# A change to a kernel

A Trainium2 kernel in Tile. Each change is traced through the code before it is run; then its result is given, and at the end why.

## The inputs

From the reference program:

~~~python
D_MODEL = 1024
BATCH = 1
SEQ = 512
DEPTH = 1
GRID_W = 64
CTX_LEN = 256
NA_HEADS = 8
NA_HEAD_DIM = 64
NA_WIDTH = NA_HEADS * NA_HEAD_DIM
NA_KH = 8
NA_KW = 16
NA_QB_W = 16
NA_KB_W = NA_QB_W + NA_KW
NA_NCB = GRID_W // NA_QB_W
HG_HEADS = 4
HG_DK = 128
HG_WIDTH = HG_HEADS * HG_DK
HG_CHUNK = 64
MIX_WIDTH = NA_WIDTH + HG_WIDTH
IN_COLS = 3 * NA_WIDTH + 5 * HG_WIDTH
PEER_HEADS = 8
PEER_NKEYS = 128
PEER_EXPERTS = PEER_NKEYS * PEER_NKEYS
PEER_TOPK = 16
PEER_DQ = 256
PEER_BLOCK = 128
N_MOD = 6
EPS = 1e-6
kernel_name = "hybrid_natten_hgrn2_peer_dit_layer"
_drawn_inputs = setup_inputs
def setup_inputs(seed: int = 0) -> dict:
    key = jax.random.key(seed)
    ks = jax.random.split(key, 18)
    def nrm(k, shape, scale):
        return jax.random.normal(k, shape, jnp.float32) * scale
    return {
        'x': nrm(ks[0], (BATCH, SEQ, D_MODEL), 1.0),
        'c': nrm(ks[1], (BATCH, D_MODEL), 1.0),
        'ctx': nrm(ks[2], (BATCH, CTX_LEN, D_MODEL), 1.0),
        'c_ctx': nrm(ks[3], (D_MODEL,), 1.0),
        'w_mod': nrm(ks[4], (DEPTH, D_MODEL, N_MOD * D_MODEL), 0.5 * D_MODEL ** -0.5),
        'b_mod': nrm(ks[5], (DEPTH, N_MOD * D_MODEL), 0.01),
        'norm1': 1.0 + nrm(ks[6], (DEPTH, D_MODEL), 0.05),
        'norm2': 1.0 + nrm(ks[7], (DEPTH, D_MODEL), 0.05),
        'w_in': nrm(ks[8], (DEPTH, D_MODEL, IN_COLS), D_MODEL ** -0.5),
        'w_out': nrm(ks[9], (DEPTH, MIX_WIDTH, D_MODEL), MIX_WIDTH ** -0.5),
        'na_rpb': nrm(ks[10], (DEPTH, NA_HEADS, 2 * NA_KH - 1, 2 * NA_KW - 1), 0.2),
        'hg_lb': nrm(ks[11], (DEPTH + 1, 2, HG_WIDTH), 1.0),
        'hg_norm': 1.0 + nrm(ks[12], (DEPTH, HG_WIDTH), 0.05),
        'peer_wq': nrm(ks[13], (DEPTH, D_MODEL, PEER_HEADS * PEER_DQ), D_MODEL ** -0.5),
        'peer_keys': nrm(ks[14], (DEPTH, PEER_HEADS, 2, PEER_NKEYS, PEER_DQ // 2), (PEER_DQ // 2) ** -0.5),
        'peer_u': nrm(ks[15], (DEPTH, PEER_EXPERTS, D_MODEL), D_MODEL ** -0.5),
        'peer_v': nrm(ks[16], (DEPTH, PEER_EXPERTS, D_MODEL), PEER_HEADS ** -0.5),
        'norm_f': 1.0 + nrm(ks[17], (D_MODEL,), 0.05),
    }
def setup_inputs(seed=0):
    import zlib
    import numpy as np
    out = dict(_drawn_inputs(seed))
    spreads = {}
    factors = {'ctx': 2.84,
     'b_mod': 5.42,
     'norm1': 5.128,
     'norm2': 18.254,
     'na_rpb': 8.0,
     'hg_lb': 5.21,
     'hg_norm': 6.628}
    for name, (base, spread) in spreads.items():
        noise = np.random.default_rng([zlib.crc32(name.encode()), seed]).standard_normal(out[name].shape)
        drawn = base * np.exp(spread * noise) if base else spread * noise
        out[name] = jnp.asarray(drawn.astype(out[name].dtype))
    for name, factor in factors.items():
        out[name] = (out[name] * factor).astype(out[name].dtype)
    return out
~~~

## The kernel

This version passes the check below. Parts that the changes do not touch are left out, as marked.

~~~python
import itertools
from contextlib import ExitStack
import numpy as np
import concourse.bass as bass
import concourse.tile as tile
from concourse import mybir
from concourse._compat import with_exitstack
from concourse.masks import make_identity
F32 = mybir.dt.float32
F32R = mybir.dt.float32r
F16 = mybir.dt.float16
U32 = mybir.dt.uint32
I32 = mybir.dt.int32
AF = mybir.ActivationFunctionType
ALU = mybir.AluOpType
AX = mybir.AxisListType
PSUM = bass.MemoryType.PSUM
P = 128
D = 1024
KT = D // P
T = 512
TC = 256
NT = T // P
GW = 64
ROWS = T // GW
NAH, NAD = 8, 64
HGH = 4
NL = 7
PH, NK, TOPK = 8, 128, 16
EPS = 1e-6
NEG = -1.0e30
UP = 2.0 ** 62
VBLOCKS = ((0, 1), (2, 3), (4, 5), (6, 7), (1, 4), (3, 6))
WINDOW = ((0, 1), (1, 4), (2, 5), (2, 3))
WTYPE = (0, 1, 1, 2)
def act_tables(tc, name):
    tc.keep_in_program_order(tc.nc.scalar.preload_act_table_set(name))
LN_EXP = "natural_log_exp_and_others"
def split(nc, hi, lo, src, hi_eng=None, lo_eng=None):
    if hi_eng is nc.scalar or hi_eng is None:
        nc.scalar.activation(out=hi, in_=src, func=AF.Copy)
    else:
        hi_eng.tensor_copy(out=hi, in_=src)
    (lo_eng or nc.vector).tensor_tensor(out=lo, in0=src, in1=hi.bitcast(F32), op=ALU.subtract)
def mm3(nc, out, lhs, rhs, n, start=True, stop=True):
    for k in range(n):
        (lh, ll), (rh, rl) = lhs(k), rhs(k)
        nc.tensor.matmul(out=out, lhsT=lh, rhs=rh, start=start and k == 0, stop=False)
        nc.tensor.matmul(out=out, lhsT=lh, rhs=rl, start=False, stop=False)
        nc.tensor.matmul(out=out, lhsT=ll, rhs=rh, start=False, stop=stop and k == n - 1)
def rstd_newton(nc, room, ss, n, eng):
    v, y, t = room
    nc.vector.tensor_scalar(out=v, in0=ss, scalar1=1.0 / n, scalar2=EPS, op0=ALU.mult, op1=ALU.add)
    nc.scalar.activation(out=t, in_=v, func=AF.Ln)
    nc.scalar.activation(out=y, in_=t, func=AF.Exp, scale=-0.5)
    eng.tensor_tensor(out=t, in0=y, in1=y, op=ALU.mult)
    eng.tensor_tensor(out=t, in0=t, in1=v, op=ALU.mult)
    nc.vector.tensor_scalar(out=t, in0=t, scalar1=-0.5, scalar2=1.5, op0=ALU.mult, op1=ALU.add)
    eng.tensor_tensor(out=y, in0=y, in1=t, op=ALU.mult)
    return y
@with_exitstack
def layer(ctx: ExitStack, tc: tile.TileContext, a: dict):
    nc = tc.nc
    const = ctx.enter_context(tc.tile_pool(name="const", bufs=1))
    ident = const.tile([P, P], F32, name="ident")
    make_identity(nc, ident)
    ones = const.tile([P, P], F32, name="ones")
    nc.vector.memset(ones, 1.0)
    cols = const.tile([P, a["cols"].shape[1]], F32, name="cols")
    nc.sync.dma_start(out=cols, in_=a["cols"])
    bmod = cols[:, 0:48]
    n1c, n2c, hgc = cols[:, 48:56], cols[:, 56:64], cols[:, 64:68]
    ccols = cols[:, 68:84].rearrange("p (k c) -> p k c", c=2)
    modx = const.tile([P, 48], F32, name="modx")
    modc = const.tile([P, 16], F32, name="modc")
    s1x = const.tile([P, KT], F32, name="s1x")
    s1c = const.tile([P, KT], F32, name="s1c")
    s2x = const.tile([P, KT], F32, name="s2x")
    proj_pool = tc.tile_pool(name="proj", bufs=1)
    proj = proj_pool.__enter__()
    ff = [proj.tile([P, 4, 512], F32, name=f"ff{d}") for d in range(2)]
    ffc = [proj.tile([P, 2, 512], F32, name=f"ffc{d}") for d in range(2)]
    vi = proj.tile([P, 4, 512], F32, name="vi")
    vic = proj.tile([P, 2, 512], F32, name="vic")
    kna = proj.tile([P, 4, T], F32, name="kna")
    knac = proj.tile([P, 4, TC], F32, name="knac")
    vna = proj.tile([P, 6, 512], F32, name="vna")
    vnac = proj.tile([P, 2, 512], F32, name="vnac")
    qh = proj.tile([P, 4, T], F32, name="qh")
    sg = proj.tile([P, 4, T], F32, name="sg")
    qna = proj.tile([P, 4, T], F32, name="qna")
    dram = ctx.enter_context(tc.tile_pool(name="dram", bufs=1, space=bass.MemoryType.DRAM))
    v_dram = dram.tile([T, 512], F32, name="v_dram")
    input_projection(tc, a, const, ident, ones, cols, bmod, n1c, hgc, ccols, modx, modc, s1x, s1c,
                     ff, ffc, vi, vic, kna, knac, vna, vnac, qh, sg, qna, v_dram)
    right = ExitStack()
    early = right.enter_context(tc.tile_pool(name="early", bufs=2, side="right", reuse_waits="tile"))
    mixp = right.enter_context(tc.tile_pool(name="mixp", bufs=1, side="right", reuse_waits="tile"))
    mix = mixp.tile([P, KT, T], F32, name="mix")
    mixers(tc, a, early, ident, ones, ff, ffc, vi, vic, kna, knac, vna, vnac, qh, sg, qna, mix)
    proj_pool.__exit__(None, None, None)
    h2p = ctx.enter_context(tc.tile_pool(name="h2p", bufs=1, reuse_waits="tile"))
    h2 = [h2p.tile([P, KT, T], F32R, name=f"h2{i}") for i in range(2)]
    hg = h2p.tile([P, D], F32, name="hg")
    xnat = dram.tile([T, D], F32, name="xnat")
    nc.vector.tensor_tensor(out=modx[:, 16:48], in0=modx[:, 16:48], in1=bmod[:, 16:48], op=ALU.add)
    nc.vector.scalar_tensor_tensor(out=s2x, in0=modx[:, 32:40], scalar=1.0, in1=n2c, op0=ALU.add, op1=ALU.mult)
    output_projection(tc, a, ident, ones, modx, s2x, mix, h2, hg, xnat)
    right.close()
    experts(tc, ctx, a, dram, ident, modx, h2, hg, xnat)
def pairs(n):
    return [(x, y) for x in range(n) for y in range(n // (x + 1))]
NEAR, NC_ = len(pairs(8)), len(pairs(TOPK))
WBLK = 32
REP = 4
GSCALE = 2.0 ** 14
ND = NT - 1
GRP = 4
NG = NK // GRP
TD = ND * P
class Retrieval:
    def __init__(self, tc, ctx, a):
        nc = self.nc = tc.nc
        self.tc, self.a = tc, a
        self.pool = lambda c, name, bufs, **kw: c.enter_context(tc.tile_pool(name=name, bufs=bufs, reuse_waits="tile", **kw))
        one = self.pool(ctx, "r1", 1)
        self.top = one.tile([P, NT, PH, TOPK], F32, name="top")
        self.ex = one.tile([P, NT, PH, TOPK], F32, name="ex")
    def top16(self, vals, ids, src):
        nc = self.nc
        rest = self.wk.tile([P, NK], F32, name="rest", bufs=2)[:, 0:src.shape[-1]]
        nc.vector.max(vals[:, 0:8], src)
        nc.vector.max_index(ids[:, 0:8], vals[:, 0:8], src)
        nc.vector.match_replace(rest, vals[:, 0:8], src, -3.0e38)
        nc.vector.max(vals[:, 8:16], rest)
        nc.vector.max_index(ids[:, 8:16], vals[:, 8:16], rest)
    def run(self, h2, step):
        nc, a = self.nc, self.a
        with ExitStack() as ctx:
            w = Weights(self.tc, ctx, a["wq"], WQB, 256)
            wk = self.wk = self.pool(ctx, "rwk", 1)
            ps = self.pool(ctx, "rps", 2, space=PSUM)
            at = wk.tile([P, NC_ + NEAR], F32, name="at")
            nc.scalar.dma_start(out=at, in_=a["at"])
            self.at_all = wk.tile([P, NC_, 8], F16, name="at_all")
            self.at_near = wk.tile([P, NEAR, 8], F16, name="at_near")
            for dst, sl in ((self.at_all, slice(0, NC_)), (self.at_near, slice(NC_, NC_ + NEAR))):
                nc.gpsimd.tensor_copy(out=dst, in_=at[:, sl][:, :, None].to_broadcast(list(dst.shape)))
            ranking = iter(())
            cols = []
            def load(p):
                if p < PH:
                    w.load(p, pin=p > 0)
                    cols.append([w.col(c) for c in range(2)])
            load(0)
            for p in range(PH):
                keys = wk.tile([P, 2, NK], F32, name="keys", bufs=2)
                nc.sync.dma_start(out=keys, in_=a["keys"][:, 2 * p:2 * p + 2])
                s = wk.tile([P, 2, NT, NK], F32, name="score", bufs=2)
                for c in range(2):
                    qp = ps.tile([P, T], F32, name="qp")
                    mm3(nc, qp, cols[p][c], lambda k: tuple(t[:, k] for t in h2), KT)
                    q = wk.tile([P, T], F32, name="q", bufs=2)
                    nc.scalar.activation(out=q, in_=qp, func=AF.Copy)
                    sp = ps.tile([P, NT, NK], F32, name="sp")
                    for m in range(NT):
                        nc.tensor.matmul(out=sp[:, m], lhsT=q[:, m * P:(m + 1) * P], rhs=keys[:, c], start=True, stop=True)
                    if c:
                        load(p + 1)
                    nc.scalar.activation(out=s[:, c], in_=sp, func=AF.Copy)
                if p < PH - 1:
                    step()
                if p % 2 == 0:
                    val = wk.tile([P, NT, 2, 2, TOPK], F32, name="val", bufs=2)
                    idx = wk.tile([P, NT, 2, 2, TOPK], U32, name="idx", bufs=2)
                for m in range(NT):
                    for c in range(2):
                        self.top16(val[:, m, p % 2, c], idx[:, m, p % 2, c], s[:, c, m])
                        next(ranking, None)
                if p % 2:
                    for _ in ranking:
                        pass
                    rows = lambda t: t.rearrange("p m h c k -> p (m h) c k")
                    ranking = self.rank(p - 1, rows(val), rows(idx))
            for _ in ranking:
                pass
    def add_pairs(self, eng, dst, src, n):
        x = at = 0
        while x < n:
            ny = n // (x + 1)
            nx = sum(1 for u in range(x, n) if n // (u + 1) == ny)
            shape = [P, src.shape[1], nx, ny]
            eng.tensor_tensor(out=dst[:, :, at:at + nx * ny].rearrange("p r (x y) -> p r x y", y=ny),
                              in0=src[:, :, 0, x:x + nx][:, :, :, None].to_broadcast(shape),
                              in1=src[:, :, 1, 0:ny][:, :, None, :].to_broadcast(shape), op=ALU.add)
            x, at = x + nx, at + nx * ny
    def rank(self, p, val, idx):
        nc, wk, R = self.nc, self.wk, 2 * NT
        idf = wk.tile([P, R, 2, TOPK], F32, name="idf")
        nc.gpsimd.tensor_scalar(out=idf[:, :, 0], in0=idx[:, :, 0], scalar1=float(NK), scalar2=None, op0=ALU.mult)
        nc.gpsimd.tensor_copy(out=idf[:, :, 1], in_=idx[:, :, 1])
        cand = wk.tile([P, R, NC_], F32, name="cand")
        cide = wk.tile([P, R, NC_], F32, name="cide")
        near = wk.tile([P, R, NEAR], F32, name="near")
        self.add_pairs(nc.vector, cand, val, TOPK)
        yield
        self.add_pairs(nc.gpsimd, near, idf, 8)
        self.add_pairs(nc.gpsimd, cide, idf, TOPK)
        pos = wk.tile([P, R, TOPK], U32, name="pos")
        posf = wk.tile([P, R, TOPK], F16, name="posf")
        sums = [0] * R
        for r in range(R):
            self.top16(self.top[:, r // 2, p + r % 2], pos[:, r], cand[:, r])
            if r % 2:
                yield
        nc.vector.tensor_copy(out=posf, in_=pos)
        late = None
        for r in range(0, R, 2):
            hits = []
            for k0, n, at, e in ((0, NEAR, self.at_near, near), (8, NC_, self.at_all, cide)):
                shape = [P, 2, n, 8]
                hot = wk.tile(shape, F16, name=f"hot{k0}")
                hit = wk.tile(shape, F32, name=f"hit{k0}", bufs=2)
                sl = slice(k0, k0 + 8)
                nc.vector.tensor_tensor(out=hot, in0=at[:, None].to_broadcast(shape),
                                        in1=posf[:, r:r + 2, sl][:, :, None, :].to_broadcast(shape), op=ALU.is_equal)
                eng = nc.vector if p == PH - 2 and (r // 2, k0) in LASTV else nc.gpsimd
                eng.tensor_tensor(out=hit, in0=hot, in1=e[:, r:r + 2][:, :, :, None].to_broadcast(shape), op=ALU.mult)
                hits.append((self.ex[:, r // 2, p:p + 2, sl], hit))
            yield
            for out, hit in late or ():
                nc.vector.tensor_reduce(out=out, in_=hit.rearrange("p h n k -> p h k n"), axis=AX.X, op=ALU.add)
            late = hits
        yield
        for out, hit in late:
            nc.vector.tensor_reduce(out=out, in_=hit.rearrange("p h n k -> p h k n"), axis=AX.X, op=ALU.add)
    def softmax(self, wk):
        nc = self.nc
        top = self.top.rearrange("p m h k -> p (m h) k")
        sm = wk.tile([P, NT * PH], F32, name="sm")
        bc = lambda t: t.to_broadcast([P, NT * PH, TOPK])
        mx = wk.tile([P, NT * PH], F32, name="mx")
        nc.vector.tensor_copy(out=mx, in_=top[:, :, 0])
        nc.vector.tensor_tensor(out=top, in0=top, in1=bc(mx[:, :, None]), op=ALU.subtract)
        nc.scalar.activation(out=top, in_=top, func=AF.Exp)
        nc.vector.tensor_reduce(out=sm, in_=top, axis=AX.X, op=ALU.add)
        nc.vector.reciprocal(out=sm, in_=sm)
        nc.vector.tensor_tensor(out=top, in0=top, in1=bc(sm[:, :, None]), op=ALU.mult)
    def slots(self, m, wk, ps, ident, eT, gw):
        nc = self.nc
        flat = lambda t: t[:, m].rearrange("p h k -> p (h k)")
        sl = slice(m * P, (m + 1) * P)
        eu, ru = (wk.tile([P, P], U32, name=n) for n in ("eu", "ru"))
        rc = wk.tile([P, 2, P], F32, name="rc")
        nc.vector.tensor_copy(out=eu, in_=flat(self.ex))
        t = ps.tile([P, 3, P], F32, name="et", bufs=1)
        for i, (op, imm) in enumerate(((ALU.logical_shift_right, 7), (ALU.bitwise_and, NK - 1))):
            nc.vector.tensor_scalar(out=ru, in0=eu, scalar1=imm, scalar2=None, op0=op)
            nc.vector.tensor_copy(out=rc[:, i], in_=ru)
            nc.tensor.transpose(out=t[:, i], in_=rc[:, i], identity=ident)
        nc.tensor.transpose(out=t[:, 2], in_=flat(self.top), identity=ident)
        times = lambda x: x[:, :, None].to_broadcast([P, P, REP])
        for i in range(2):
            nc.scalar.activation(out=eT[:, i, sl], in_=times(t[:, i]), func=AF.Copy)
        nc.scalar.activation(out=gw[:, 0, sl], in_=times(t[:, 2]), func=AF.Copy, scale=GSCALE)
        nc.vector.scalar_tensor_tensor(out=gw[:, 1, sl], in0=times(t[:, 2]), scalar=GSCALE, in1=gw[:, 0, sl], op0=ALU.mult, op1=ALU.subtract)
class Routing:
    NB, DB = 4, 8
    def __init__(self, tc, ctx, a, ps, eT, g, W):
        nc = self.nc = tc.nc
        pool = lambda name, bufs, **kw: ctx.enter_context(tc.tile_pool(name=name, bufs=bufs, reuse_waits="tile", **kw))
        self.wk, self.st, self.ps = pool("wwk", 3), pool("wst", 2), ps
        self.eT, self.g, self.W = eT, g, W
        raw = self.st.tile([P, NK, WBLK], F32, name="stage").rearrange("p i t -> p (i t)")[:, 0:NK]
        nc.scalar.dma_start(out=raw, in_=a["iota"])
        self.iota = self.wk.tile([P, self.DB, NK], F16, name="iota16", bufs=1)
        nc.vector.tensor_copy(out=self.iota, in_=raw[:, None].to_broadcast([P, self.DB, NK]))
    def block(self, b):
        nc, NB, DB = self.nc, self.NB, self.DB
        stage = self.st.tile([P, NK, WBLK], F32, name="stage")
        runs = lambda x: x.rearrange("p t (n r) -> p t n r", r=REP)
        for g in range(0, WBLK, DB):
            at = b * WBLK + g
            hot, hg = (self.wk.tile([P, 2, DB, NK], F16, name=n) for n in ("hot", "hg"))
            some = lambda x, i: x[:, i, at:at + DB][:, :, None].to_broadcast([P, DB, NK // REP, REP])
            for i in range(2):
                nc.vector.tensor_tensor(out=runs(hot[:, i]), in0=runs(self.iota), in1=some(self.eT, i), op=ALU.is_equal)
            for i in range(2):
                nc.vector.tensor_tensor(out=runs(hg[:, i]), in0=runs(hot[:, 0]), in1=some(self.g, i), op=ALU.mult)
            for h in range(0, DB, NB):
                o = self.ps.tile([P, NB, NK], F32, name="wo")
                for t in range(NB):
                    for i in range(2):
                        nc.tensor.matmul(out=o[:, t], lhsT=hot[:, 1, h + t], rhs=hg[:, i, h + t], start=(i == 0), stop=(i == 1))
                nc.scalar.activation(out=stage[:, :, g + h:g + h + NB].rearrange("p i t -> p t i"), in_=o, func=AF.Copy,
                                     scale=1.0 / GSCALE)
        nc.sync.dma_start(out=self.W[:, :, b].rearrange("g j x -> j g x"), in_=stage.rearrange("j (g i) t -> j g (i t)", i=GRP))
class Activations:
    def __init__(self, tc, ctx, a, h2, ring, ps, dram):
        self.dram, self.spill, self.keep = dram, {}, AHEAD - 2
        self.nc, self.a, self.h2, self.ring, self.ps, self.ub = tc.nc, a, h2, ring, ps, 3
        pool = lambda name, bufs: ctx.enter_context(tc.tile_pool(name=name, bufs=bufs, reuse_waits="tile"))
        self.raw, self.sp = pool("uraw", 2), pool("usp", UBUFS)
        self.done, self.n = {}, 0
        self.lo = [tc.nc.gpsimd]
    def fetch(self, q):
        if q in self.spill:
            t = self.done[q] = self.ring.tile([P, 2, TD], F32, name="act")
            self.nc.sync.dma_start(out=t, in_=self.spill[q])
    def step(self):
        nc, i = self.nc, self.n
        if i == NK:
            return
        self.n += 1
        q, r = divmod(i, 2)
        if r == 0:
            self.pair = self.raw.tile([P, 2, KT, P], F32, name="uraw")
            nc.sync.dma_start(out=self.pair, in_=self.a["uT"][q])
            self.act = self.ring.tile([P, 2, TD], F32, name="act")
        hi = self.sp.tile([P, KT, P], F32R, name="uhi")
        lo = self.sp.tile([P, KT, P], F32R, name="ulo")
        split(nc, hi, lo, self.pair[:, r], lo_eng=self.lo[i % len(self.lo)])
        o = self.ps.tile([P, TD], F32, name="ua", bufs=self.ub)
        hh, hl = (t[:, :, 0:TD] for t in self.h2)
        for k in range(KT):
            nc.tensor.matmul(out=o, lhsT=hi[:, k], rhs=hh[:, k], start=(k == 0), stop=False)
            nc.tensor.matmul(out=o, lhsT=hi[:, k], rhs=hl[:, k], start=False, stop=False)
        for k in range(KT):
            nc.tensor.matmul(out=o, lhsT=lo[:, k], rhs=hh[:, k], start=False, stop=(k == KT - 1))
        nc.scalar.activation(out=self.act[:, r], in_=o, func=AF.Gelu)
        if r == 0:
            return
        if q < self.keep:
            self.done[q] = self.act
            return
        d = self.spill[q] = self.dram.tile([P, 2, TD], F32, name=f"act_{q}")
        nc.scalar.dma_start(out=d, in_=self.act)
def gathered(tc, a, pool, gp, idx, weight, h, acc):
    nc = tc.nc
    dots = pool.tile([P, P], F32, name="dots")
    def rows(src, s):
        t = gp.tile([P, D], F32, name="rows")
        tc.keep_in_program_order(nc.gpsimd.indirect_dma_start(
            out=t[:], out_offset=None, in_=a[src], in_offset=bass.IndirectOffsetOnAxis(ap=idx[:, s:s + 1], axis=0)))
        return t
    def dot(t, s):
        tc.keep_in_program_order(nc.vector.tensor_tensor_reduce(
            out=t, in0=t, in1=h, op0=ALU.mult, op1=ALU.add, scale=1.0, scalar=0.0, accum_out=dots[:, s:s + 1]))
    def gelu(sl):
        tc.keep_in_program_order(nc.scalar.activation(out=dots[:, sl], in_=dots[:, sl], func=AF.Gelu))
        nc.vector.tensor_tensor(out=dots[:, sl], in0=dots[:, sl], in1=weight[:, sl], op=ALU.mult)
    def axpy(t, s):
        if s == 0:
            tc.keep_in_program_order(nc.vector.tensor_scalar(
                out=acc, in0=t, scalar1=dots[:, 0:1], scalar2=None, op0=ALU.mult))
        else:
            tc.keep_in_program_order(nc.vector.scalar_tensor_tensor(
                out=acc, in0=t, scalar=dots[:, s:s + 1], in1=acc, op0=ALU.mult, op1=ALU.add))
    queue = []
    for n in range(2 * P + GLAG):
        if n in (P // 2 + LATE, P + LATE):
            gelu(slice(n - LATE - P // 2, n - LATE))
        if len(queue) == GLAG or n >= 2 * P:
            use, t, s = queue.pop(0)
            use(t, s)
        if n < 2 * P:
            s = n % P
            queue.append((dot, rows("u", s), s) if n < P else (axpy, rows("v", s), s))
        yield
GLAG = 6
LATE = 6
LASTV = ((0, 0), (0, 8), (2, 0), (2, 8))
WQB = 8
AHEAD, UBUFS = 9, 3
RSTEPS, WSTEPS = 3, 3
GAPS = (4, 4)
GMIX, GEND = 3.5, 123
def experts(tc, ctx, a, dram, ident, modx, h2, hg, xnat):
    nc = tc.nc
    pool = lambda c, name, bufs, **kw: c.enter_context(tc.tile_pool(name=name, bufs=bufs, reuse_waits="tile", **kw))
    keep = pool(ctx, "pkeep", 1)
    ring = pool(ctx, "ring", AHEAD)
    wctx = ExitStack()
    ups = pool(wctx, "ups", 1, space=PSUM)
    gate_dram = dram.tile([1, D], F32, name="gate_dram")
    nc.sync.dma_start(out=gate_dram.rearrange("o (k p) -> p (o k)", p=P), in_=modx[:, 40:48])
    W = dram.tile([NG, NK, TD // WBLK, GRP * WBLK], F32, name="W")
    idx = keep.tile([P, P], I32, name="gidx")
    weight = keep.tile([P, P], F32, name="gweight")
    gacc = keep.tile([P, D], F32, name="gacc")
    uctx = ExitStack()
    up = Activations(tc, uctx, a, h2, ring, ups, dram)
    def steps(n):
        for _ in range(n):
            up.step()
    with ExitStack() as c2:
        c2.enter_context(tc.using_default_side("right"))
        ret = Retrieval(tc, c2, a)
        ret.run(h2, lambda: steps(RSTEPS))
        steps(GAPS[0])
        for g in range(2):
            sl = hg[:, g * 512:(g + 1) * 512]
            t = ups.tile([P, 4, P], F32, name="ut")
            for k in range(4):
                nc.tensor.transpose(out=t[:, k], in_=sl[:, k * P:(k + 1) * P], identity=ident)
            nc.scalar.activation(out=sl, in_=t.rearrange("p k d -> p (k d)"), func=AF.Copy)
        one = pool(c2, "w1", 1)
        eT = one.tile([P, 2, TD, REP], F16, name="eT")
        gw = one.tile([P, 2, TD, REP], F16, name="gw")
        ps = pool(c2, "wps", 2, space=PSUM)
        rt = Routing(tc, c2, a, ps, eT, gw, W)
        ret.softmax(one)
        for m in range(ND):
            ret.slots(m, one, ps, ident, eT, gw)
        nc.vector.tensor_copy(out=idx, in_=ret.ex[:, ND].rearrange("p h k -> p (h k)"))
        nc.gpsimd.tensor_copy(out=weight, in_=ret.top[:, ND].rearrange("p h k -> p (h k)"))
        for b in range(TD // WBLK):
            steps(WSTEPS)
            rt.block(b)
        steps(GAPS[1] + up.n % 2)
    wctx.close()
    up.ps = pool(ctx, "ups", 1, space=PSUM)
    up.ub = 2
    with ExitStack() as c2:
        c2.enter_context(tc.using_default_side("right"))
        vp = pool(c2, "vp", 2)
        gather = gathered(tc, a, keep, pool(c2, "grows", GLAG + 2), idx, weight, hg, gacc)
        def more(n):
            for _ in range(n):
                next(gather, None)
        vps = pool(c2, "vps", 1, space=PSUM)
        acc = [vps.tile([P, D], F32, name=f"acc{m}") for m in range(ND)]
        tail = None
        up.lo, up.keep = [nc.vector, nc.gpsimd], NK
        lead = 2 * (AHEAD - 1)
        plain = max(0, up.n - lead)
        rate = (2 * P + GLAG) / (plain + GMIX * (NK - lead - plain) + GEND - NK + lead)
        due = 0.0
        for q in range(AHEAD):
            up.fetch(q)
        for c in range(NK):
            g, i = divmod(c, GRP)
            if i == 0:
                w = vp.tile([P, TD // WBLK, GRP, WBLK], F32, name="w")
                nc.sync.dma_start(out=w.rearrange("j b i t -> j (b i t)"), in_=W[g].rearrange("j b x -> j (b x)"))
            if i % 2 == 0:
                q = c // 2
                up.fetch(q + AHEAD)
                raw = vp.tile([P, 2, D], F32, name="vraw")
                nc.sync.dma_start(out=raw, in_=a["vP"][q])
                wp = w[:, :, i:i + 2]
                rows = lambda t: t.rearrange("j i (b t) -> j b i t", t=WBLK)
                nc.gpsimd.tensor_tensor(out=wp, in0=wp, op=ALU.mult, in1=rows(up.done[q]))
                wh = vp.tile([P, 2, TD], F32R, name="wh")
                wl = vp.tile([P, 2, TD], F32R, name="wl")
                split(nc, rows(wh), rows(wl), wp)
                vs = []
            vh = vp.tile([P, D], F32R, name="vhi", bufs=3)
            vl = vp.tile([P, D], F32R, name="vlo", bufs=3)
            split(nc, vh, vl, raw[:, i % 2])
            vs.append((i % 2, vh, vl))
            mixed = up.n < min(NK, c + lead)
            due += rate * (GMIX if mixed else 1)
            more(int(due))
            due -= int(due)
            if mixed:
                up.step()
            last = c == NK - 1
            if c == NK - 2:
                continue
            for m in range(ND):
                sl = slice(m * P, (m + 1) * P)
                for r, vh, vl in vs:
                    for x, y in ((wh, vh), (wh, vl), (wl, vh)):
                        for d in range(2):
                            nc.tensor.matmul(out=acc[m][:, d * 512:(d + 1) * 512], lhsT=x[:, r, sl], rhs=y[:, d * 512:(d + 1) * 512],
                                             start=(c == 0 and y is vh and x is wh),
                                             stop=(last and r == 1 and x is wl))
            vs = []
            if up.n == NK and tail is None:
                uctx.close()
                tail = pool(uctx, "tail", 2, side="left")
                ends = final_rows(a, nc, tail, gate_dram)
                xs = [tail.tile([P, D], F32, name=f"tx{m}", bufs=1) for m in range(NT)]
                for m in range(NT):
                    nc.sync.dma_start(out=xs[m], in_=xnat[m * P:(m + 1) * P])
                act_tables(tc, LN_EXP)
        more(2 * P + GLAG)
        for m in (ND, *range(ND)):
            finish(nc, a, tail, ends, xs[m], gacc if m == ND else acc[m], m)
    uctx.close()
def final_rows(a, nc, pool, gate_dram):
    rows = [pool.tile([P, D], F32, name=n, bufs=1) for n in ("gate", "nf")]
    for t, src in zip(rows, (gate_dram, a["nf"])):
        nc.gpsimd.dma_start(out=t, in_=src.broadcast_to([P, D]))
    return rows
def finish(nc, a, pool, rows, x, acc, m):
    gate, nf = rows
    sq = pool.tile([P, D], F32, name="tsq")
    v, y, t = (pool.tile([P, 1], F32, name=n) for n in ("tv", "ty", "tt"))
    nc.vector.tensor_tensor(out=sq, in0=acc, in1=gate, op=ALU.mult)
    nc.vector.tensor_tensor(out=x, in0=x, in1=sq, op=ALU.add)
    nc.scalar.activation(out=sq, in_=x, func=AF.Square, accum_out=v)
    nc.vector.tensor_scalar(out=v, in0=v, scalar1=1.0 / D, scalar2=EPS, op0=ALU.mult, op1=ALU.add)
    nc.scalar.activation(out=t, in_=v, func=AF.Ln)
    nc.scalar.activation(out=y, in_=t, func=AF.Exp, scale=-0.5)
    nc.vector.tensor_tensor(out=t, in0=y, in1=y, op=ALU.mult)
    nc.vector.tensor_tensor(out=t, in0=t, in1=v, op=ALU.mult)
    nc.vector.tensor_scalar(out=t, in0=t, scalar1=-0.5, scalar2=1.5, op0=ALU.mult, op1=ALU.add)
    nc.vector.tensor_tensor(out=y, in0=y, in1=t, op=ALU.mult)
    nc.vector.scalar_tensor_tensor(out=x, in0=x, scalar=y, in1=nf, op0=ALU.mult, op1=ALU.mult)
    nc.sync.dma_start(out=a["out"][m * P:(m + 1) * P], in_=x)
class Weights:
    def __init__(self, tc, ctx, src, bufs, n=512):
        self.tc, self.nc, self.src, self.n = tc, tc.nc, src, n
        self.raw = ctx.enter_context(tc.tile_pool(name="wraw", bufs=2, reuse_waits="tile"))
        self.ring = ctx.enter_context(tc.tile_pool(name="wsp", bufs=bufs, reuse_waits="tile"))
    def load(self, b, pin=False, lo_eng=None):
        nc, self.pieces = self.nc, []
        lo_eng = lo_eng or nc.vector
        for q in range(4):
            raw = self.raw.tile([P, 2, self.n], F32, name="raw")
            nc.sync.dma_start(out=raw, in_=self.src[b, :, 2 * q:2 * q + 2])
            hi = self.ring.tile([P, 2, self.n], F32R, name="whi")
            lo = self.ring.tile([P, 2, self.n], F32R, name="wlo")
            copy = nc.scalar.activation(out=hi, in_=raw, func=AF.Copy)
            if pin:
                self.tc.keep_in_program_order(copy)
            lo_eng.tensor_tensor(out=lo, in0=raw, in1=hi.bitcast(F32), op=ALU.subtract)
            self.pieces.append((hi, lo))
        return self
    def col(self, ct):
        pieces = self.pieces
        return lambda k: tuple(t[:, k % 2, ct * P:(ct + 1) * P] for t in pieces[k // 2])
    def full(self):
        pieces = self.pieces
        return lambda k: tuple(t[:, k % 2] for t in pieces[k // 2])
def output_projection(tc, a, ident, ones, modx, s2x, mix, h2, hg, xnat):
    nc = tc.nc
    with ExitStack() as ctx:
        ctx.enter_context(tc.using_default_side("right"))
        w = Weights(tc, ctx, a["w_out"], 5)
        xp = ctx.enter_context(tc.tile_pool(name="xp2", bufs=1, reuse_waits="tile"))
        wk = ctx.enter_context(tc.tile_pool(name="owk", bufs=2, reuse_waits="tile"))
        ps = ctx.enter_context(tc.tile_pool(name="ops", bufs=3, space=PSUM, reuse_waits="tile"))
        xT = xp.tile([P, KT, T], F32, name="xT2")
        ss = ps.tile([P, T], F32, name="oss", bufs=1)
        ms = [xp.tile([P, KT, T], F32R, name=f"ms{i}") for i in range(2)]
        w.load(0)
        nc.sync.dma_start(out=xT, in_=a["xT"])
        for k in range(KT):
            split(nc, ms[0][:, k], ms[1][:, k], mix[:, k])
        for ct in range(KT):
            if ct == 4:
                w.load(1)
            o = ps.tile([P, T], F32, name="oo")
            mm3(nc, o, w.col(ct % 4), lambda k: tuple(t[:, k] for t in ms), KT)
            nc.vector.scalar_tensor_tensor(out=xT[:, ct], in0=o, scalar=modx[:, 16 + ct:17 + ct], in1=xT[:, ct],
                                           op0=ALU.mult, op1=ALU.add)
            sq = (xp if ct == 0 else wk).tile([P, T], F32, name="sq0" if ct == 0 else "sq")
# ... lines 561 to 567 left out
        y = rstd_newton(nc, [xp.tile([P, T], F32, name=f"rs{i}") for i in range(3)], ss, D, nc.vector)
        for m in range(NT):
            for g in range(2):
                t = ps.tile([P, 4, P], F32, name="ot", bufs=2)
                for k in range(4):
                    nc.tensor.transpose(out=t[:, k], in_=xT[:, 4 * g + k, m * P:(m + 1) * P], identity=ident)
                xn = wk.tile([P, 512], F32, name="xn")
                nc.scalar.activation(out=xn, in_=t.rearrange("p k d -> p (k d)"), func=AF.Copy)
                nc.scalar.dma_start(out=xnat[m * P:(m + 1) * P, g * 512:(g + 1) * 512], in_=xn)
        for k in range(KT):
            h = wk.tile([P, T], F32, name="h", bufs=4)
            (nc.gpsimd if k in HMUL else nc.vector).tensor_tensor(out=h, in0=xT[:, k], in1=y, op=ALU.mult)
            nc.scalar.activation(out=h, in_=h, func=AF.Identity, scale=s2x[:, k:k + 1], bias=modx[:, 24 + k:25 + k])
            split(nc, h2[0][:, k], h2[1][:, k], h, hi_eng=nc.scalar if k in HHI else nc.vector, lo_eng=nc.gpsimd if k in HLO else nc.vector)
            nc.gpsimd.tensor_copy(out=hg[:, k * P:(k + 1) * P], in_=h[:, T - P:])
HMUL, HHI, HLO = (4, 6), (2, 4, 6), (1, 3, 5)
def mixers(tc, a, wk0, ident, ones, ff, ffc, vi, vic, kna, knac, vna, vnac, qh, sg, qna, mix):
    nc = tc.nc
    with ExitStack() as ctx:
        ctx.enter_context(tc.using_default_side("right"))
        pool = lambda name, bufs, **kw: ctx.enter_context(tc.tile_pool(name=name, bufs=bufs, reuse_waits="tile", **kw))
        cst = pool("mcst", 1)
        wk = pool("mwk", 2)
        gp = pool("mpg", 3, space=PSUM)
        ps = pool("mps", 2, space=PSUM)
        tree = [cst.tile([P, (NL + 1) * P], F32R, name=f"tree{d}") for d in range(2)]
        after = [wk0.tile([P, P], F32R, name=f"after{d}", bufs=1) for d in range(2)]
        total = wk0.tile([P, 2], F32R, name="total", bufs=1)
        masks = cst.tile([P, 2 * NL, P // 2], U32, name="masks")
        amat = [cst.tile([P, HGH, P], F32, name=f"amat{c}") for c in range(4)]
        wmask = cst.tile([P, 3, 256], F32, name="wmask")
        nc.sync.dma_start(out=wmask, in_=a["wmask"])
        def window_bias(h):
            bias = wk.tile([P, 3, 256], F32, name="bias", bufs=1)
            nc.sync.dma_start(out=bias, in_=a["bias"][h])
            (nc.gpsimd if h else nc.vector).tensor_tensor(out=bias, in0=bias, in1=wmask, op=ALU.add)
            return bias
# ... lines 605 to 611 left out
        def log_f(f):
            t = wk0.tile([P, 512], F32, name="lft")
            g = wk0.tile([P, 512], F32, name="lfg")
            hi = wk0.tile([P, 512], F32R, name="lfh")
            lo = wk0.tile([P, 512], F32R, name="lfl")
            nc.vector.tensor_scalar(out=t, in0=f, scalar1=UP, scalar2=1.0, op0=ALU.mult, op1=ALU.min)
            nc.vector.tensor_scalar(out=g, in0=f, scalar1=1.0 / UP, scalar2=None, op0=ALU.max)
            nc.scalar.activation(out=t, in_=t, func=AF.Ln)
            nc.scalar.activation(out=g, in_=g, func=AF.Ln)
            nc.vector.tensor_tensor(out=g, in0=g, in1=t, op=ALU.add)
            split(nc, hi, lo, g, hi_eng=nc.vector, lo_eng=nc.vector)
            return hi, lo
        def decayed_keys(d, f, hi, lo):
            e = gp.tile([P, 512], F32, name="G")
            nc.tensor.matmul(out=e, lhsT=after[d], rhs=hi, start=True, stop=False)
            nc.tensor.matmul(out=e, lhsT=after[d], rhs=lo, start=False, stop=True)
            x = wk0.tile([P, 512], F32, name="kx", bufs=1)
            nc.scalar.activation(out=x, in_=e, func=AF.Exp)
            kd = wk0.tile([P, 512], F32, name="kd")
            nc.vector.scalar_tensor_tensor(out=kd, in0=f, scalar=1.0, in1=x, op0=ALU.subtract, op1=ALU.mult)
            return kd
        def new_state(d, kd, v, dec, old):
            u = gp.tile([P, HGH, P], F32, name="G")
# ... lines 635 to 637 left out
            s = wk0.tile([P, HGH, P], F32, name=f"state{d}")
# ... lines 639 to 645 left out
        def ctx_state(d, m, hi, lo, s):
            dec = None
            if s is not None:
                t = gp.tile([P, HGH, 2], F32, name="G")
                for h in range(HGH):
                    for i, x in enumerate((hi, lo)):
                        nc.tensor.matmul(out=t[:, h], lhsT=x[:, h * P:(h + 1) * P], rhs=total,
                                         start=(i == 0), stop=(i == 1))
                de = wk0.tile([P, HGH, 2], F32, name="de")
                nc.scalar.activation(out=de, in_=t, func=AF.Exp)
                dec = [de[:, h, 0:1] for h in range(HGH)]
            return new_state(d, decayed_keys(d, ffc[d][:, m], hi, lo), vic[:, m], dec, s)
        def hg_decays(d, c, hi, lo, first, last):
            f = ff[d][:, c]
            def k_transposed(src, bias):
                kp = gp.tile([P, HGH, P], F32, name="G")
                for h in range(HGH):
                    nc.tensor.transpose(out=kp[:, h], in_=src[:, h * P:(h + 1) * P], identity=ident)
                k = wk.tile([P, HGH, P], F32, name="kT", bufs=1)
                nc.scalar.activation(out=k, in_=kp, func=AF.Identity, scale=-1.0, bias=bias)
                return k
            q = qh[:, :, c * P:(c + 1) * P]
            if first:
                fs = wk0.tile([P, 512], F32, name="kx", bufs=1)
                nc.gpsimd.tensor_tensor(out=fs, in0=ff[0][:, c], in1=ff[1][:, c], op=ALU.add)
                k = k_transposed(fs, 2.0)
                g = gp.tile([P, HGH, P], F32, name="G")
# ... lines 673 to 676 left out
            qk = wk.tile([P, NL + 1, HGH, P], F32, name="qk")
            end = P - 1 if d == 0 else 0
            dec = wk.tile([P, HGH], F32, name="dec")
            for g in range(2):
                for h in range(HGH):
                    e = ps.tile([P, 512], F32, name="E")
# ... lines 683 to 697 left out
        def hg_levels(d, c, qk, levels):
            for l in levels:
                g = gp.tile([P, HGH, P], F32, name="G")
                for h in range(HGH):
                    nc.tensor.matmul(out=g[:, h], lhsT=qk[:, l, h], rhs=qk[:, l, h], start=True, stop=True)
                later = lambda t: t.rearrange("p h (b x t) -> p h b x t", x=2, t=1 << l)[:, :, :, 1 - d]
                mask = masks[:, d * NL + l].rearrange("p (b t) -> p b t", t=1 << l)[:, None]
                nc.vector.copy_predicated(later(amat[c]), mask.to_broadcast([P, HGH, 64 >> l, 1 << l]), later(g))
        def hg_read(d, c, state, qk, dec, kd, first):
            o = gp.tile([P, HGH, P], F32, name="G")
# ... lines 708 to 718 left out
        def hg_out(c):
            o = oacc[c].rearrange("p h t -> p (h t)")
            sq = wk0.tile([P, 512], F32, name="kx", bufs=1)
            nc.scalar.activation(out=sq, in_=o, func=AF.Square)
            ss = gp.tile([P, 512], F32, name="G")
            nc.tensor.matmul(out=ss, lhsT=ones, rhs=sq, start=True, stop=True)
            y = rstd_newton(nc, [wk0.tile([P, 512], F32, name=x) for x in ("lft", "lfg", "kd")], ss, P, nc.vector)
            nc.vector.tensor_tensor(out=y, in0=y, in1=o, op=ALU.mult)
            y = y.rearrange("p (h t) -> p h t", h=HGH)
            sl = slice(c * P, (c + 1) * P)
            nc.vector.tensor_tensor(out=mix[:, 4:8, sl], in0=y, in1=sg[:, :, sl], op=ALU.mult)
        def na_scores(h, cb):
# ... lines 731 to 736 left out
            s = ps.tile([P, 512], F32, name="S")
# ... lines 738 to 742 left out
            m = wk.tile([P, 1], F32, name="nm")
            z = wk.tile([P, 1], F32, name="nz")
            nc.vector.tensor_reduce(out=m, in_=s, axis=AX.X, op=ALU.max, negate=True)
            p = wk.tile([P, 512], F32, name="np")
            nc.scalar.activation(out=p, in_=s, func=AF.Exp, bias=m, accum_out=z)
            return h, cb, p, z
        def na_values(h, cb, p, z):
# ... lines 750 to 752 left out
            pt = ps.tile([P, 4, P], F32, name="T", bufs=1)
            for i in range(4):
                nc.tensor.transpose(out=pt[:, i], in_=p[:, i * P:(i + 1) * P], identity=ident)
            pT = wk.tile([P, 4, P], F32, name="npT")
            nc.scalar.activation(out=pT, in_=pt, func=AF.Copy)
            o = gp.tile([P, P], F32, name="G")
# ... lines 759 to 766 left out
        def na():
            if todo:
                pending.append(na_scores(*todo.pop(0)))
            if pending:
                na_values(*pending.pop(0))
# ... lines 772 to 796 left out
def input_projection(tc, a, const, ident, ones, cols, bmod, n1c, hgc, ccols, modx, modc, s1x, s1c,
                     ff, ffc, vi, vic, kna, knac, vna, vnac, qh, sg, qna, v_dram):
    nc = tc.nc
    with ExitStack() as ctx:
        ctx.enter_context(tc.using_default_side("right"))
        pool = lambda name, bufs, **kw: ctx.enter_context(tc.tile_pool(name=name, bufs=bufs, reuse_waits="tile", **kw))
        hc_p = pool("hc", 1)
        hc = [hc_p.tile([P, KT, TC], F32R, name=f"hc{i}") for i in range(2)]
# ... lines 805 to 807 left out
        hx = [hx_p.tile([P, KT, T], F32R, name=f"hx{i}") for i in range(2)]
        w = Weights(tc, ctx, a["w_in"], 5)
        pp = pool("pps", 5, space=PSUM, side="left")
        bank = lambda shape: pp.tile(shape, F32, name="pj")
# ... lines 812 to 817 left out
        sc = lbp.tile([P, KT, 2], F32, name="sc")
# ... lines 819 to 827 left out
        lb = lbp.tile([P, 2, 512], F32, name="lb")
        omlb = lbp.tile([P, 2, 512], F32, name="omlb")
        wms = itertools.cycle([t[:, i:i + 2] for t in (vi, *ff) for i in (0, 2)] + [vna[:, 4:6], *ffc])
        hs = itertools.cycle([vna[:, j] for j in range(4)])
        def mod_columns(g):
            mps = bank([2, 512])
            for h in range(4):
                wm = next(wms)
                nc.sync.dma_start(out=wm, in_=a["wmA"][g, :, 2 * h:2 * h + 2])
                for k in range(2):
                    nc.tensor.matmul(out=mps, lhsT=sc[:, 2 * h + k], rhs=wm[:, k],
                                     start=(h == 0 and k == 0), stop=(h == 3 and k == 1))
            mrow = ev.tile([P, 512], F32, name="ev")[0:2]
            nc.scalar.activation(out=mrow, in_=mps, func=AF.Copy)
            return mrow
        def mod_rows(j):
            wm = flat(next(wms))
            nc.sync.dma_start(out=wm, in_=a["wmB"][j - 4 * MODG])
            for out, t, md in ((flat(qna)[:, 0:D], crows[0], modx), (wm, crows[1], modc)):
                nc.vector.tensor_tensor_reduce(out=out, in0=wm, in1=t, op0=ALU.mult, op1=ALU.add, scale=1.0,
                                               scalar=0.0, accum_out=md[:, j:j + 1])
        def normalise(src, n):
            sums = [kna[:, 2, 0:n], kna[:, 3, 0:n]]
            for k in range(KT):
                i = k // 4
                sq = sums[i] if k % 4 == 0 else next(hs)[:, 0:n]
                nc.scalar.activation(out=sq, in_=src(k), func=AF.Square)
                if k % 4:
# ... lines 856 to 863 left out
        def hidden(src, n, s1, md, dst):
            for k in range(KT):
                h = next(hs)[:, 0:n]
                nc.scalar.activation(out=h, in_=src(k), func=AF.Identity,
                                     scale=s1[:, k:k + 1], bias=md[:, k:k + 1])
                split(nc, dst[0][:, k], dst[1][:, k], h, hi_eng=nc.vector, lo_eng=nc.vector if n == T else nc.gpsimd)
        mrows = [mod_columns(0)]
        norm = normalise(xT, T)
        next(norm)
        lower_bound(nc, lbp, bank, ident, cols[:, 84:100], lb, omlb)
        for j in range(4 * MODG, 16):
            mod_rows(j)
        next(norm, None)
        mrows.append(mod_columns(1))
        mrows.append(mod_columns(2))
        nc.sync.dma_start(out=flat(qna), in_=a["cT"])
        w.load(0, pin=True, lo_eng=nc.gpsimd)
        cn = normalise(cT, TC)
        next(cn)
        next(cn, None)
        mcol = bank([P, MODG * 4, 2])
        for j in range(4 * MODG):
# ... lines 886 to 893 left out
        def gates(b):
            for j in range(8 * b - 16, 8 * b - 8) if 2 <= b < 6 else ():
                wm = next(rows)
                tc.keep_in_program_order(nc.gpsimd.dma_start(out=wm, in_=a["wmB"][16 - 4 * MODG + j]))
                tc.keep_in_program_order(nc.vector.tensor_tensor_reduce(
                    out=wm, in0=wm, in1=crow, op0=ALU.mult, op1=ALU.add, scale=1.0, scalar=0.0,
                    accum_out=modx[:, 16 + j:17 + j]))
        def load(b):
            if b:
                w.load(b, pin=b == 1)
            gates(b - 1)
            return w
        def tok(hh, m):
            return lambda k: tuple(t[:, k, m * P:(m + 1) * P] for t in hh)
        def nat(w, k_outer=False):
            rhs = w.full()
            if k_outer:
                bs = [bank([P, 512]) for _ in range(4)]
                for k in range(KT):
                    for m in range(4):
                        mm3(nc, bs[m], lambda _: tok(hx, m)(k), lambda _: rhs(k), 1, k == 0, k == KT - 1)
                yield from enumerate(bs)
            for m in range(4 if k_outer else 0, 6):
                ps_ = bank([P, 512])
                mm3(nc, ps_, tok(hx, m) if m < 4 else tok(hc, m - 4), rhs, KT)
                yield m, ps_
        def tr(w):
            for ct in range(4):
                ps_ = bank([P, 512])
                mm3(nc, ps_, w.col(ct), lambda k: tuple(t[:, k] for t in hx), KT)
                yield ct, ps_
        for d in range(2):
            for m, ps_ in nat(load(d), d == 0):
                s = ev.tile([P, 512], F32, name="ev")
# ... lines 928 to 932 left out
        nc.gpsimd.tensor_copy(out=crow, in_=crows[0])
        rows = itertools.cycle([row0] + [flat(sg[:, 2 * j:2 * j + 2]) for j in range(2)])
        for m, ps_ in nat(load(2)):
            nc.scalar.activation(out=vi[:, m] if m < 4 else vic[:, m - 4], in_=ps_, func=AF.Copy)
        for ct, ps_ in tr(load(3)):
            s = ev.tile([P, 512], F32, name="ev")
# ... lines 939 to 941 left out
        for m in range(2):
            ps_ = bank([P, 512])
            mm3(nc, ps_, tok(hc, m), w4.full(), KT)
            kn = ev.tile([P, 512], F32, name="ev")
# ... lines 946 to 955 left out
        for m, ps_ in nat(load(5)):
# ... lines 957 to 959 left out
            vn = ev.tile([P, 512], F32, name="ev")
# ... lines 961 to 966 left out
        for ct, ps_ in tr(load(6)):
            s = ev.tile([P, 512], F32, name="ev")
# ... lines 969 to 976 left out
MODG = 3
def lower_bound(nc, pool, bank, ident, z, lb, omlb):
    t = [pool.tile([P, 8], F32, name=f"lb{i}") for i in range(5)]
# ... lines 980 to 995 left out
def hg_constants():
# ... lines 997 to 1000 left out
    for l in range(NL):
        mid = (x >> (l + 1) << (l + 1)) + (1 << l)
        right = x >= mid
        tree[0, :, l] = np.where(right, (j >= mid) & (j <= x), (j > x) & (j < mid))
        tree[1, :, l] = np.where(right, (j >= mid) & (j < x), (j >= x) & (j < mid))
        m = (j >> (l + 1) == x >> (l + 1)) & (j < mid) & right
        masks[l], masks[NL + l] = m[:, right[0]], m.T[:, ~right[0]]
    tree[0, :, NL], tree[1, :, NL] = j <= x, j >= x
    after = np.stack([j > x, j < x]).astype(np.float32)
    return tree.reshape(2, P, -1), after, np.ascontiguousarray(masks.transpose(1, 0, 2))
def window_bias(rpb):
    r, c = (v.reshape(P, 1) for v in np.divmod(np.arange(P), 16))
    bias, mask = [], []
    for qc0, w0, order in ((0, 0, (0, 1, 2, 3)), (16, 8, (1, 2, 0, 3)), (48, 32, (0, 1, 2, 3))):
        b, rk, ck = (v.reshape(1, 256) for v in np.unravel_index(np.arange(256), (4, 8, 8)))
        kc = w0 + np.array(order)[b] * 8 + ck
        qc = qc0 + c
        start = np.clip(qc - 8, 0, GW - 16)
        bias.append(rpb[:, rk - r + 7, np.clip(kc - qc + 15, 0, 30)])
        mask.append(np.where((kc >= start) & (kc < start + 16), 0.0, NEG))
    return np.ascontiguousarray(np.stack(bias, 2)), np.stack(mask, 1).astype(np.float32)
def layout(x, c, ctx, c_ctx, w_mod, b_mod, norm1, norm2, w_in, w_out, na_rpb, hg_lb, hg_norm,
# ... lines 1023 to 1038 left out
    o["wq"] = wtile(peer_wq[0], 256)
    o["keys"] = f(peer_keys[0].reshape(2 * PH, NK, P).transpose(2, 0, 1))
    o["iota"] = f(np.broadcast_to(np.arange(NK, dtype=np.float32), (P, NK)))
    far = pairs(TOPK)
    o["at"] = f(np.broadcast_to(np.array([*range(NC_), *(far.index(t) for t in pairs(8))], np.float32), (P, NC_ + NEAR)))
    o["uT"] = f(peer_u[0].reshape(NK // 2, 2, P, KT, P).transpose(0, 4, 1, 3, 2))
    o["vP"] = f(peer_v[0].reshape(NK // 2, 2, P, D).transpose(0, 2, 1, 3))
    o["u"] = f(peer_u[0])
    o["v"] = f(peer_v[0])
# ... lines 1048 to 1051 left out
def kernel(**inputs):
    import concourse.bacc as bacc
    from concourse.bass_utils import run_bass_kernel_spmd
    nc = bacc.Bacc("TRN2", target_bir_lowering=False, num_devices=1)
    arrays = layout(**{k: np.asarray(v) for k, v in inputs.items()})
    aps = {n: nc.dram_tensor(n, t.shape, mybir.dt.from_np(t.dtype), kind="ExternalInput").ap() for n, t in arrays.items()}
    aps["out"] = nc.dram_tensor("out", (T, D), F32, kind="ExternalOutput").ap()
    with tile.TileContext(nc) as tc:
        layer(tc, aps)
    r = run_bass_kernel_spmd(nc, [arrays], core_ids=[0])
    return r.results[0]["out"].reshape(1, T, D)
~~~

## The check

Each version is built for the chip and then run in the instruction-level simulator with its race detector on. The run must end, and the outputs must be finite and agree with the reference within bounds. A version can fail by a data race, a semaphore race, a deadlock, NaN or inf, wrong values, a read of memory that it has not written, or a refusal by the build. The simulator fills memory that was never written with NaN and refuses most reads of bytes that still belong to an earlier tile. Tile gives a tile its slot at its first write; tiles of one tag take their slots in the order in which the code first writes them, while other ready work may be reordered; a deadlock over slots is found when the kernel is built. The race detector takes semaphore waits and drains, with what follows from them, as order. Queue order serves between TensorE's matmuls and transposes, except in the row-tile case below; on another engine it does not order a compute instruction's write after an earlier compute instruction's read, whatever the distance. It also counts as data races, when nothing orders them, two engines on one PSUM bank and 32-partition quadrant, reads included; two matmuls from different row tiles of one tiling mode into one bank and quadrant; and two Pool instructions in which different Q7 cores both read or both write the same 16 partitions, the cores being counted from each operand's start partition. A wait on an engine's compute instruction covers its earlier compute instructions. Most reads of SBUF or PSUM bytes last written under another tensor's name are refused, padding included.

## Change 1, to the kernel above

~~~diff
--- before.py
+++ after.py
@@ -367,13 +367,14 @@
             s = n % P
             queue.append((dot, rows("u", s), s) if n < P else (axpy, rows("v", s), s))
         yield
-GLAG = 6
+GLAG = 5
 LATE = 6
 LASTV = ((0, 0), (0, 8), (2, 0), (2, 8))
 WQB = 8
 AHEAD, UBUFS = 9, 3
 RSTEPS, WSTEPS = 3, 3
 GAPS = (4, 4)
+WGATHER = 3
 GMIX, GEND = 3.5, 123
 def experts(tc, ctx, a, dram, ident, modx, h2, hg, xnat):
     nc = tc.nc
@@ -393,9 +394,10 @@
     def steps(n):
         for _ in range(n):
             up.step()
+    right = ExitStack()
     with ExitStack() as c2:
         c2.enter_context(tc.using_default_side("right"))
-        ret = Retrieval(tc, c2, a)
+        ret = Retrieval(tc, right, a)
         ret.run(h2, lambda: steps(RSTEPS))
         steps(GAPS[0])
         for g in range(2):
@@ -404,6 +406,12 @@
             for k in range(4):
                 nc.tensor.transpose(out=t[:, k], in_=sl[:, k * P:(k + 1) * P], identity=ident)
             nc.scalar.activation(out=sl, in_=t.rearrange("p k d -> p (k d)"), func=AF.Copy)
+        gather = gathered(tc, a, keep, pool(right, "grows", GLAG + 2), idx, weight, hg, gacc)
+        slots = itertools.count()
+        def more(n):
+            for _ in range(n):
+                next(slots)
+                next(gather, None)
         one = pool(c2, "w1", 1)
         eT = one.tile([P, 2, TD, REP], F16, name="eT")
         gw = one.tile([P, 2, TD, REP], F16, name="gw")
@@ -417,6 +425,8 @@
         for b in range(TD // WBLK):
             steps(WSTEPS)
             rt.block(b)
+            if b:
+                more(WGATHER)
         steps(GAPS[1] + up.n % 2)
     wctx.close()
     up.ps = pool(ctx, "ups", 1, space=PSUM)
@@ -424,17 +434,13 @@
     with ExitStack() as c2:
         c2.enter_context(tc.using_default_side("right"))
         vp = pool(c2, "vp", 2)
-        gather = gathered(tc, a, keep, pool(c2, "grows", GLAG + 2), idx, weight, hg, gacc)
-        def more(n):
-            for _ in range(n):
-                next(gather, None)
         vps = pool(c2, "vps", 1, space=PSUM)
         acc = [vps.tile([P, D], F32, name=f"acc{m}") for m in range(ND)]
         tail = None
         up.lo, up.keep = [nc.vector, nc.gpsimd], NK
         lead = 2 * (AHEAD - 1)
         plain = max(0, up.n - lead)
-        rate = (2 * P + GLAG) / (plain + GMIX * (NK - lead - plain) + GEND - NK + lead)
+        rate = (2 * P + GLAG - next(slots)) / (plain + GMIX * (NK - lead - plain) + GEND - NK + lead)
         due = 0.0
         for q in range(AHEAD):
             up.fetch(q)
@@ -488,6 +494,7 @@
         more(2 * P + GLAG)
         for m in (ND, *range(ND)):
             finish(nc, a, tail, ends, xs[m], gacc if m == ND else acc[m], m)
+    right.close()
     uctx.close()
 def final_rows(a, nc, pool, gate_dram):
     rows = [pool.tile([P, D], F32, name=n, bufs=1) for n in ("gate", "nf")]
~~~

### Trace

1. The hunks, in order.
   - `GLAG = 6` becomes 5: queue depth in `gathered`, and buffer count `GLAG + 2` of pool `grows`, now 7 slots of [128, 1024] F32 (tag `rows`).
   - `WGATHER = 3` is new.
   - A stack `right` is opened before `c2`, and `Retrieval(tc, right, a)` puts pool `r1` (`top`, `ex`) in it.
   - The gather generator, `grows`, a counter `slots` and `more` are created after the `hg` transposes and before pool `w1`.
   - After `rt.block(b)` with b > 0, `more(WGATHER)` runs.
   - The old creation of `grows` in the second `c2` goes, and `rate` subtracts `next(slots)`.
   - `right.close()` follows the second `c2`. No PSUM tag changes.

2. `GLAG = 5` against the queue. For n = 0 to 4 the queue fills. At n = 5 `len(queue) == GLAG` pops entry 0, then entry 5 is appended. Entry e is popped at n = e + 5. `LATE` stays 6, so the first `gelu` comes at n = 70 with slice(0, 64). Entry 63 was popped at n = 68, so `dots[:, 63]` is written before it. The second comes at n = 134, slice(64, 128), and entry 127 was popped at n = 132. `axpy` entry 128 (s = 0) is popped at n = 133 and reads `dots[:, 0]`, gelued at 70. `axpy` s = 64 is popped at n = 197, after the gelu at 134. The end, n = 256 to 260, pops the last five entries: `n in range(2 * P + GLAG)` gives 261 trips. The counts agree.

3. Slots of `rows`. At most five tiles wait in the queue and one is in use, against 7 buffers. Each `rows` call writes a tile in code order, and each tile is released by its `dot` or `axpy`, which does not wait on any later gather. No cycle arises.

4. Are the operands of the early gathers written? `gathered` is a generator, so its body starts at the first `next`, in `more(3)` after block b = 1. By then the code has traced `ret.softmax(one)`, `nc.vector.tensor_copy(out=idx, ...)` and `nc.gpsimd.tensor_copy(out=weight, ...)`. `hg` was transposed and copied back by the two `activation` calls before the generator was made. All three are whole-tile writes under the names read, and Tile orders the reads after them. `idx` is I32 and holds expert numbers below 16384. The gather is issued on gpsimd, which the Trainium skill names as the engine for indirect DMA.

5. The count. b = 1 to 11 calls `more(3)`: 33 trips, entries 0 to 32 fetched and entries 0 to 27 dotted. `next(slots)` then returns 33, the number of calls already made, and the rate numerator is 261 − 33 = 228. In the second phase `more` still drives the same generator, and `more(2 * P + GLAG)` drains what is left; `next(gather, None)` tolerates exhaustion. No gelu falls in the first 33 trips, so the activation tables in the routing phase are unaffected.

6. Stack nesting. `c2` first sets the default side to right, then `r1` opens on `right`. The pools of `ret.run` close inside it. `grows` opens on top of `r1`, then `w1`, `wwk` and `wst` on top of that, and `c2` closes those three before `vp` opens above `grows`. At the end `vp` closes with `c2`, then `right.close()` releases `grows` and `r1`. The order is last-in first-out. The `ex` and `top` tiles are alive for all their reads.

7. Does the space hold? `r1` and `grows` now live longer, so the phases are added up per partition. Left side, live in both phases:
   - `const`: `ident` 512, `ones` 512, `cols` at least 100 × 4 = 400, `modx` 192, `modc` 64, three of 32: about 1,776.
   - `h2p`: 2 × 16,384 + 4,096 = 36,864.
   - `pkeep`: 512 + 512 + 4,096 + `dots` 512 = 5,632.
   - `ring`: 9 × 2 × 384 × 4 = 27,648.
   - `uraw`: 2 × 8,192 = 16,384.
   - `usp`: 3 × (4,096 + 4,096) = 24,576.
   
   The left sum is 112,880.

8. Final phase, right side. `vp`: `w` 2 × 6,144 = 12,288; `vraw` 2 × 8,192 = 16,384; `wh` and `wl` 4 × 3,072 = 12,288; `vhi` and `vlo` 6 × 4,096 = 24,576; together 65,536. Before the change `grows` was 8 × 4,096 = 32,768. The total was 112,880 + 98,304 = 211,184. The Trainium skill's SBUF page gives 224 KiB active less 16 KiB of DMA-descriptor scratch, which is about 208 KiB. That left about 1,600 bytes. After the change `grows` is 28,672 and `r1` is 2 × 4 × 8 × 16 × 4 = 4,096, again 32,768. The final phase is unchanged, which is evidently what the cut of `GLAG` buys.

9. Routing phase, right side, where `grows` is now also open.
   - `r1`: 4,096.
   - `grows`: 7 × 4,096 = 28,672.
   - `w1`: `eT` 2 × 384 × 4 × 2 = 6,144, `gw` 6,144, `sm` 128, `mx` 128, `eu` 512, `ru` 512, `rc` 1,024: 14,592.
   - `wwk`: `hot` 2 × 8 × 128 × 2 = 4,096 and `hg` 4,096, three buffers each: 24,576; `iota16` 2,048: 26,624.
   - `wst`: `stage` 128 × 32 × 4 = 16,384, two buffers: 32,768.
   
   The right sum is 106,752. With the left side it is 219,632 bytes, 214.5 KiB. That is about 6,640 bytes above 208 KiB. Padding can only add to it.

10. Could any of these be absent at that time? `uraw` and `usp` belong to `uctx`, which closes only when `up.n == NK` in the second loop. `ring` and `pkeep` are in the layer's context. `h2` feeds `up.step()` throughout. `w1`, `wwk` and `wst` are all open during `rt.block(b)`. `early` and `mixp` were closed by the caller's `right.close()`, and `proj` earlier; neither is counted. The tag `stage` is shared by `raw` and the stage tile, and it is counted once. Without `grows` the phase needed 190,960 bytes and left about 21,900, so a 28,672-byte pool does not fit between the two sides.

11. Retrieval phase, for completeness: `grows` opens after `ret.run` returns and `r1` was already there, so it keeps its earlier total. PSUM gains no tile, and the gathers bring no PSUM access before `vps`.

12. Weighing. The gather order, the lag arithmetic and the operand sources all close. The remaining fault is independent of the schedule: pool `grows` overlaps the routing pools, which brings the partition to 219,632 bytes against about 208 KiB. The forecast is that allocation fails while the kernel is built, before any simulation. The residual doubt is whether the builder's actual limit lies above the 208 KiB figure; the passing totals, all within 208 KiB, do not suggest so.

Verdict before the run: the build refuses it (chance of passing: 10 in 100).

### Result

The version was refused by the build.

~~~text
ValueError: Not enough space for pool "wst" with 32 kb per partition, max_allocated=0 in MemoryType.SB. There was 25.34375 kb per partition left
  Pool allocated at kernel.py:271
  line 1067, in kernel: layer(tc, aps)
~~~

## Trying a fix

Step 9 found it. Pool `wst` needs 32 KiB and 25.34375 KiB is left, so 6,816 bytes are missing: step 9's 6,640 plus 176. One buffer less in `wwk` frees 8,192 bytes and keeps the early gathers and their seven `rows` slots.

~~~diff
--- before.py
+++ after.py
@@ -270,5 +270,5 @@
         nc = self.nc = tc.nc
         pool = lambda name, bufs, **kw: ctx.enter_context(tc.tile_pool(name=name, bufs=bufs, reuse_waits="tile", **kw))
-        self.wk, self.st, self.ps = pool("wwk", 3), pool("wst", 2), ps
+        self.wk, self.st, self.ps = pool("wwk", 2), pool("wst", 2), ps
         self.eT, self.g, self.W = eT, g, W
         raw = self.st.tile([P, NK, WBLK], F32, name="stage").rearrange("p i t -> p (i t)")[:, 0:NK]
~~~

The tags `hot` and `hg` drop from 24,576 to 16,384 bytes, so `wst` finds 34,144 bytes for its 32,768, with 1,376 to spare. Each `block` group uses one tile of each tag and its matmuls wait on no later group, so two buffers close no cycle. The final phase keeps its passing total. What remains is a hidden ordering fault in the early gathers, whose operands step 4 found written first. Chance of passing: 88 in 100.

The patched version passed the check.

The pass confirms that the shortage was the fault: with 8,192 bytes freed in `wwk` the build and the simulator accept the early gathers; the patched version was not run on a chip. The patch cures the fault. It gives up the third buffer of `hot` and `hg`, and with it some room for overlap in `block`; nothing of the change is undone. `GLAG = 3` would free as much in `grows`, but no run tried it.

## Why change 1 failed

The builder's message gives the rule: a pool must fit in what is left of the partition. The size of 224 KiB less 16 KiB of scratch is from the Trainium skill's SBUF page. In the earlier kernel `grows` opened only in the second `c2`, after the routing pools had closed, and that protected the same routing lines.

On a chip. The build refuses this version, so no program exists and nothing reaches a chip.

The trace in hindsight. The forecast was right, and step 9 decided it. The message implies 176 bytes more than its overrun. The trace counted `cols` as "at least 100" columns, left padding out and counted from about 208 KiB; how the gap divides is not printed. The result settles the doubt in step 12 about a limit above 208 KiB. The patched version passed with the same early gathers, which supports steps 2 to 6 on lag, slots, operands and pool nesting, and step 8 on the final phase.

To carry over. When a pool is opened earlier so that its work overlaps another phase, add up every pool open in that phase on both sides, in bytes; a saving that balances the later phase need not balance the earlier one.
